# A change to a kernel

A Trainium2 kernel in raw Bass. Each change is traced through the code before it is run; then its result is given, and at the end why.

## The inputs

From the reference program:

~~~python
D_MODEL = 2048
BATCH = 1
SEQ = 256
DEPTH = 1
D_RNN = 2048
RNN_HEADS = 16
RNN_BLOCK = D_RNN // RNN_HEADS
CONV_WIDTH = 4
LRU_C = 8.0
MLA_HEADS = 16
Q_LORA = 512
KV_LORA = 512
QK_NOPE = 128
QK_ROPE = 64
V_HEAD = 128
ROPE_THETA = 10000.0
Q_BLOCK = 128
PEER_HEADS = 8
N_KEYS = 128
N_EXPERTS = N_KEYS * N_KEYS
D_KEY = 256
PEER_TOPK = 16
PEER_CHUNK = 128
DN_ALPHA = (2.0 * DEPTH) ** 0.25
DN_BETA = (8.0 * DEPTH) ** -0.25
LN_EPS = 1e-5
RMS_EPS = 1e-6
IN_WIDTHS = (D_RNN, D_RNN, Q_LORA, KV_LORA, QK_ROPE, D_MODEL, D_MODEL)
IN_COLS = sum(IN_WIDTHS)
IN_SPLITS = tuple(int(v) for v in np.cumsum(IN_WIDTHS)[:-1])
kernel_name = "hybrid_rglru_mla_peer_deepnorm_adaln"
~~~

The reference program's inputs, by name, type and shape:

~~~text
x: float32 [1, 256, 2048]
c: float32 [1, 2048]
positions: int32 [1, 256]
w_ada: float32 [1, 2048, 12288]
b_ada: float32 [1, 12288]
w_in: float32 [1, 2048, 9280]
conv_w: float32 [1, 4, 2048]
conv_b: float32 [1, 2048]
w_rg_a: float32 [1, 16, 128, 128]
b_rg_a: float32 [1, 2048]
w_rg_x: float32 [1, 16, 128, 128]
b_rg_x: float32 [1, 2048]
rg_lambda: float32 [1, 2048]
w_rnn_out: float32 [1, 2048, 2048]
q_norm_g: float32 [1, 512]
w_uq: float32 [1, 512, 3072]
kv_norm_g: float32 [1, 512]
w_ukv: float32 [1, 512, 4096]
w_mla_out: float32 [1, 2048, 2048]
w_o: float32 [1, 2048, 2048]
ln1_g: float32 [1, 2048]
ln1_b: float32 [1, 2048]
peer_wq: float32 [1, 2048, 2048]
peer_keys: float32 [1, 2, 128, 128]
peer_u: float32 [1, 16384, 2048]
peer_v: float32 [1, 16384, 2048]
ln2_g: float32 [1, 2048]
ln2_b: float32 [1, 2048]
~~~

## The kernel

This version passes the check below. Parts that the changes do not touch are left out, as marked.

~~~python
import math
from contextlib import ExitStack
import numpy as np
import concourse.bass as bass
from concourse import mybir
F32 = mybir.dt.float32
F32R = mybir.dt.float32r
U32 = mybir.dt.uint32
I32 = mybir.dt.int32
ALU = mybir.AluOpType
ACT = mybir.ActivationFunctionType
AX_X = mybir.AxisListType.X
P = 128
D = 2048
S = 256
NT = S // P
KT = D // P
# ... lines 18 to 22 left out
PH, NK, TOPK = 8, 128, 16
# ... lines 24 to 34 left out
RING = 4
B_QC, B_KVC, B_XR, B_G, B_G2, B_RNN, B_MLA, B_O, B_WQ, B_END = 0, 1, 2, 10, 12, 18, 22, 26, 30, 34
ADA_UNITS = 2 * KT
SLOT_BASE = ADA_UNITS // RING - B_XR
# ... lines 39 to 41 left out
K_ID, K_MASK, K_ROT, K_IOTA, K_INVF, K_ONES, K_END = 0, 128, 512, 640, 656, 657, 785
# ... lines 43 to 66 left out
def layouts(a):
# ... lines 68 to 74 left out
    out = {
# ... lines 76 to 86 left out
        "keysT": a["peer_keys"][0].transpose(2, 0, 1).reshape(P, 2 * NK),
# ... lines 88 to 109 left out
def build(nc, t, out):
    with ExitStack() as ctx:
        def sem(name):
            return ctx.enter_context(nc.semaphore(name))
        with nc.sbuf_tensor("front", [P, FRONT], F32) as front, nc.sbuf_tensor("arena", [P, ARENA], F32) as arena:
# ... lines 115 to 118 left out
        ps = ctx.enter_context(nc.psum_tensor("ps", [P, 8, 512], F32))
        R_RING, R_MODS, R_PADA = 0, 8192, 16384
        R_HT, R_WORK, R_HG, R_G, R_OT, R_SM = 0, 4096, 14336, 18432, 26624, 30720
        def at(off, n):
            return arena[:, off:off + n]
        def infront(off, n):
            return front[:, off:off + n]
# ... lines 126 to 132 left out
        ring = [infront(R_RING + UNIT * s, UNIT) for s in range(RING)]
        ring3 = [r.rearrange("p (t c) -> p t c", t=4) for r in ring]
        mods = [infront(R_MODS + D * i, D) for i in range(4)]
        pada = [infront(R_PADA + D * i, D) for i in range(2)]
        hT = at3(R_HT, KT, S)
# ... lines 138 to 143 left out
        ones = cst[:, K_ONES:K_ONES + P]
# ... lines 145 to 172 left out
        W = R_WORK
# ... lines 174 to 193 left out
        half_flat = [infront(R_MODS + 3 * D + 1024 * i, 1024) for i in range(2)]
# ... lines 195 to 197 left out
        o_acc2 = R_MODS + 4096
# ... lines 199 to 204 left out
        def quad(off, j):
            return infront(off + S * j, S)
        x1 = [at(W + D * i, D) for i in range(NT)]
        h2 = [at(W + 2 * D + D * i, D) for i in range(NT)]
        keysT = at3(W + 8448, 2, P)
        stage, cand, onehot = at(W + 9216, 2 * NK), at3(W + 9472, TOPK, TOPK), at3(W + 9728, 2 * TOPK, TOPK)
# ... lines 211 to 227 left out
        def by_tile(part):
            return part.rearrange("p (k s) -> p k s", k=KT)
# ... lines 230 to 233 left out
        wslot3 = [w.rearrange("p (t c) -> p t c", t=4) for w in wslot]
        ln_cols = colA[:, 0:2 * KT]
        g_col, b_col = colA[:, 32:32 + KT], colA[:, 48:48 + KT]
# ... lines 237 to 242 left out
        qT = [at3(R_G + KT * S + 1024 * i, 4, S) for i in range(2)]
# ... lines 244 to 248 left out
        in_ring = [sem(f"in_ring{i}") for i in range(RING)]
# ... lines 250 to 253 left out
        in_wq = {u: sem(f"in_wq{u}") for u in (4, 5, 6, 7, 8, 9, 10, 15)}
        half_done, score0_done, half_ok, h2T1_out = (sem(n) for n in ("half_done", "score0_done", "half_ok", "h2T1_out"))
# ... lines 256 to 260 left out
        mod_used, col_ok = sem("mod_used"), sem("col_ok")
        in_u = [sem(f"in_u{i}") for i in range(8)]
        in_v = [sem(f"in_v{i}") for i in range(8)]
        dve_s, act_s, pool_s = sem("dve_self"), sem("act_self"), sem("pool_self")
        rope_ok = sem("rope_ok")
        pool_gate, dve_gate = sem("pool_gate"), sem("dve_gate")
# ... lines 267 to 269 left out
        acc_ok, modc_done, hT_ok = (sem(n) for n in ("acc_ok", "modc_done", "hT_ok"))
        unit_used, out_act, out_dve = (sem(n) for n in ("unit_used", "out_act", "out_dve"))
# ... lines 272 to 279 left out
        var_ok, std1_ok, h2T_done, h2T_out = (sem(n) for n in ("var_ok", "std1_ok", "h2T_done", "h2T_out"))
        sc_done, sc_out, stage_ok, best_ok, gexp_ok, topk_ok, zero_ok = (sem(n) for n in (
            "sc_done", "sc_out", "stage_ok", "best_ok", "gexp_ok", "topk_ok", "zero_ok"))
        shift_ok, norm_ok, norm1_ok = sem("shift_ok"), sem("norm_ok"), sem("norm1_ok")
# ... lines 284 to 292 left out
        def _(sp):
            sp.dma_start(at(o_par, P + 24 + 6 * KT), t["par"]).then_inc(in_par, 16)
            def ada(j, i, first):
                for s in range(RING):
                    if not first:
                        sp.wait_ge(ada_used, i * 8 + (16 * j + 2 * (s - 3)))
                    sp.dma_start(ring[s], t["ada_first"][bass.ds(i * (RING * P) + (8 * j + s) * P, P), :]).then_inc(in_ring[s], 16)
# ... lines 300 to 318 left out
            def units(w, g, b):
                for s in range(RING):
                    sp.wait_ge(unit_used, b * RING + (s - 3))
                    sp.dma_start(ring[s], t[w][bass.ds(g * (RING * P) + s * P, P), :]).then_inc(in_ring[s], 16)
            sp.dma_start(at(R_G, LT * HEADS * ROPE), t["w_uqr"]).then_inc(in_uqr, 16)
            sp.wait_ge(ada_used, 2 * ADA_UNITS)
            for s in range(RING):
                sp.dma_start(ring[s][:, 0:1024], half_unit(1, s)).then_inc(in_ring[s], 16)
# ... lines 327 to 335 left out
            def unit_load(b, s):
                sp.wait_ge(unit_used, 4 * b + s - 3)
                sp.dma_start(ring[s], input_unit(b, s)).then_inc(in_ring[s], 16)
# ... lines 339 to 359 left out
            for b in range(B_XR + 3 + HEADS // 2, B_RNN):
                for s in range(RING):
                    unit_load(b, s)
            with sp.Fori(0, 4) as g:
                units("w_rnn_out_u", g, g + B_RNN)
            sp.dma_start(at(W + 8448, 2 * NK), t["keysT"]).then_inc(in_keys, 16)
# ... lines 366 to 369 left out
            sp.dma_start(ln_cols, t["ln1_c"]).then_inc(in_ln_cols, 16)
            with sp.Fori(2, 4) as g:
                units("w_mla_out_u", g, g + B_MLA)
            sp.wait_ge(unit_used, 4 * (B_RNN + 4))
            for i, n in enumerate(("ln1_g", "ln1_b")):
                sp.dma_start(ln1[i], bass.AP(t[n].tensor, t[n].offset, [[0, P], [1, D]])).then_inc(in_ln1, 16)
            with sp.Fori(0, 4) as g:
                units("w_o_u", g, g + B_O)
            def query_weights(u, landed):
# ... lines 379 to 391 stand in the diff
            query_weights(15, in_wq[15])
            for s in range(RING):
                sp.wait_ge(unit_used, 4 * B_WQ + s + 6)
                query_weights(11 + s, in_wq[5 + s])
            sp.wait_ge(sc_done, 4)
            for i, n in enumerate(NORM_ROWS):
                sp.dma_start(norm_rows[i:i + 1, :], t[n]).then_inc(in_rows, 16)
            for T in range(NT):
                for c in range(4):
# ... lines 401 to 404 left out
        def _(pool):
# ... lines 406 to 420 left out
            for e in range(TOPK):
# ... lines 422 to 428 left out
                elif s >= 4:
                    pool.wait_ge(unit_used, 4 * B_WQ + s - 3)
                pool.indirect_dma_start(uslot[s], None, t["peer_u"][0], bass.IndirectOffsetOnAxis(arena[:, o_idx + e:o_idx + e + 1].bitcast(U32), 0)
                                        ).then_inc(in_u[s], 16)
            def index_group(ix, H, e):
                pool.sem_inc(pool_gate, 1)
                me.do(pool.tensor_copy(ix[:, e % 8:e % 8 + GROUP], arena[:, bass.ds(H * TOPK + (o_idx + e), GROUP)].bitcast(U32)))
                me.wait()
                pool.sem_inc(pool_gate, 1)
# ... lines 438 to 451 left out
            def first_v(s):
                pool.wait_ge(unit_used, 4 * B_WQ + (10, 12, 13, 14, 15, 16, 16, 16)[s])
# ... lines 454 to 502 left out
        def _(pe):
            def mm(o, l, r, start, stop, **k):
                return pe.matmul(o, l, r, start=start, stop=stop, skip_group_check=True, **k)
            pe.wait_ge(in_cst, 16)
            def unit(b, s):
                o = psblock(b).rearrange("p b (h c) -> p (b h) c", h=2)
                pe.wait_ge(in_ring[s], 16 * (b + SLOT_BASE))
                w = ring[s][:, 0:1024].rearrange("p (t c) -> p t c", t=4)
                for k in range(4):
                    kt = 4 * s + k
                    for m in (2, 3):
                        last = mm(o[:, m, :], w[:, k, (m - 2) * P:(m - 1) * P], hT[:, kt, :], kt == 0 and m % 2 == 0, kt == KT - 1)
                last.then_inc(unit_used, 1)
            def early_half(j):
                pe.wait_ge(in_head[j % 2], 16 * (j // 2 + 1))
                for k in range(4):
                    kt = 4 * j + k
                    for m in range(2):
                        last = mm(ps[:, 5, m * S:(m + 1) * S], half_w[j % 2][:, k, m * P:(m + 1) * P], hT[:, kt, :], kt == 0 and m == 0, kt == KT - 1)
                last.then_inc(halves_used, 1)
            def ada_columns(j):
                pe.wait_ge(acc_ok, j + 1)
                for h in range(2):
                    for k in range(4):
                        o = S + 8 * j + 4 * h + k
                        last = mm(ps[:, 4, o:o + 1], acc[:, j, h, k * P:(k + 1) * P], ones[:, 0:1], j == 0 and h == 0 and k == 0, True)
                last.then_inc(modc_done, 1)
            def early_unit(j, c):
# ... lines 531 to 533 left out
                for k in range(4):
                    kt = 4 * j + k
                    for m in range(4):
                        last = mm(o[:, m, :], early_w[i][:, k, m * P:(m + 1) * P], hT[:, kt, :], kt == 0 and m % 2 == 0, kt == KT - 1)
                last.then_inc(unit_used, 1)
            ada_columns(0)
            for j in range(4):
# ... lines 541 to 544 left out
                for kt in range(4 * j, 4 * j + 4):
                    last = mm(ps[:, 4, 0:S], krw[:, kt, :], hT[:, kt, :], False, kt == KT - 1)
# ... lines 547 to 553 left out
            mm(ps[:, 4, 0:S], cst[:, K_ROT:K_ROT + P], krraw, True, True).then_inc(krot_done, 1)
            for i in range(2):
                pe.wait_ge(sq_ok, i + 1)
                for k in range(LT):
                    last = mm(ps[:, 6 + i, 0:S], ones, sq2[i][:, k, :], k == 0, k == LT - 1)
                last.then_inc(ssq_done, 1)
            pe.wait_ge(out_act, B_XR)
# ... lines 561 to 564 left out
            for g in range(4):
                if g == 1:
                    pe.wait_ge(std_ok, 2)
                for a in range(2):
                    for k in range(LT):
                        last = mm(ps[:, 4 + g, a * S:(a + 1) * S], uqr[:, k, (2 * g + a) * P:(2 * g + a + 1) * P], qcT[:, k, :], k == 0, k == LT - 1)
                last.then_inc(q_done, 1)
            unit(B_XR + 1, 1)
            for g in range(4):
                pe.wait_ge(q_out, g + 1)
                mm(ps[:, 4 + g, :], cst[:, K_ROT:K_ROT + P], at(o_qr + 512 * g, 512), True, True).then_inc(q_rot, 1)
# ... lines 576 to 579 left out
            def queries(h):
                b = h % 2
                pe.wait_ge(in_head[b], 32 * (h // 2 + 2))
                if h and h % 4 == 0:
                    pe.wait_ge(col_ok, h // 4)
                for k in range(LT):
                    mm(ps[:, 4, 0:S], uq[b][:, k, 0:NOPE], qcT[:, k, :], k == 0, k == LT - 1)
                for k in range(LT):
                    last = mm(ps[:, 4, S:2 * S], uk[b][:, k, :], kvT[:, k, :], k == 0, k == LT - 1)
# ... lines 589 to 596 left out
                for k in range(LT):
                    last = mm(ps[:, 7, 0:2 * VH], kvT[:, k, T * P:(T + 1) * P], uv[:, k, :], k == 0, k == LT - 1)
# ... lines 599 to 606 left out
            def scores_of(h):
# ... lines 608 to 613 left out
                half = slice(h % 2 * ROPE, (h % 2 + 1) * ROPE)
                qro = at(o_qr + S * (h // 2), S)
                for T in range(NT):
                    o = ps[:, 5, T * P:(2 * T + 1) * P]
                    n = (T + 1) * P
                    mm(o, qn[:, T * P:(T + 1) * P], kn[:, 0:n], True, False)
                    last = mm(o, qro[half, T * P:(T + 1) * P], krT[half, 0:n], False, True)
                last.then_inc(h_s, 1)
            def values(h):
                pe.wait_ge(h_tout, h + 1)
                pe.wait_ge(h_vout, min(h + 2, HEADS))
                mm(ps[:, 7, S:S + P], vv[h][:, 0, :], pT[:, 0, :], True, True)
                mm(ps[:, 7, S + P:2 * S], vv[h][:, 0, :], pT[:, 1, :], True, False)
                mm(ps[:, 7, S + P:2 * S], vv[h][:, 1, :], pT[:, 2, :], False, True).then_inc(h_o, 1)
            def gate(g, k):
                if k == 0:
                    pe.wait_ge(in_wg, 32 * (g + 1))
                    pe.wait_ge(xc_ok, g + 1)
                    pe.wait_ge(out_act, 2 * g + B_XR + 2)
                else:
                    pe.wait_ge(gates_out, 2 * g + 1)
# ... lines 635 to 643 stand in the diff
                i = 4 * (b - B_SPLIT) + s
                hi, lo = by_tile(S_HT[0]), by_tile(S_HT[1])
                wl = wlo[s].rearrange("p (t c) -> p t c", t=4)
                wh = [w.rearrange("p (t c) -> p t c", t=2) for w in head_high(i)]
                pe.wait_ge(slo_ok, min(i, 3) + 1)
                pe.wait_ge(wlo_ok, i + 1)
                for k in range(4):
                    kt = 4 * s + k
                    for m in range(0 if b >= B_G else 4):
                        cols = slice(m * P, (m + 1) * P)
                        mm(o[:, m, :], wh[k // 2][:, k % 2, cols], hi[:, kt, :], kt == 0 and m % 2 == 0, False)
                        mm(o[:, m, :], wh[k // 2][:, k % 2, cols], lo[:, kt, :], False, False)
                        last = mm(o[:, m, :], wl[:, k, cols], hi[:, kt, :], False, kt == KT - 1)
                    for T in range(NT if b >= B_G else 0):
                        rows, ot = slice(T * P, (T + 1) * P), psblock(b)[:, T, :]
                        mm(ot, hi[:, kt, rows], wh[k // 2][:, k % 2, :], kt == 0, False)
                        mm(ot, hi[:, kt, rows], wl[:, k, :], False, False)
                        last = mm(ot, lo[:, kt, rows], wh[k // 2][:, k % 2, :], False, kt == KT - 1)
                last.then_inc(unit_used, 1)
            for h in range(HEADS):
# ... lines 664 to 668 left out
                if s == 0:
                    pe.wait_ge(out_act, b - 1)
# ... lines 671 to 679 left out
                if n == 3:
                    pe.wait_ge(mod_used, KT * (g + 1))
                    mod_columns(ada_acc, 0)
# ... lines 683 to 689 left out
            def split_blocks(b0, src, evac, ready, first=0, rounds=2, between=None, behind=None):
                hi, lo = by_tile(src[0]), by_tile(src[1])
                with pe.Fori(first, rounds) as g:
                    for k2 in range(2):
# ... lines 694 to 697 left out
                        for s in range(RING):
# ... lines 699 to 702 left out
                            for k in range(4):
                                kt = 4 * s + k
                                start, end = kt == 0, kt == KT - 1
                                for T in range(NT):
                                    rows = slice(T * P, (T + 1) * P)
                                    mm(o[:, T, :], hi[:, kt, rows], wh[:, k, :], start, False)
                                    mm(o[:, T, :], hi[:, kt, rows], wl[:, k, :], False, False)
                                    last = mm(o[:, T, :], lo[:, kt, rows], wh[:, k, :], False, end)
                            last.then_inc(unit_used, 1)
                            if behind is not None:
                                behind(k2, s)
            def modulation(ch):
                pe.wait_ge(col_ok, 6 if ch == 3 else 5)
                if ch:
                    pe.wait_ge(mod_ok, ch)
                for kt in range(KT):
# ... lines 719 to 728 stand in the diff
            def attended_blocks(first, rounds, behind):
                split_blocks(B_MLA, S_OT, lambda g, k: pe.wait_ge(out_dve, g * 2 + (5 + k)),
                             first=first, rounds=rounds, ready=lambda s: pe.wait_ge(slo_ok, 12), behind=behind)
            def output_blocks(first, rounds, behind=None):
                split_blocks(B_O, S_MIX, lambda g, k: pe.wait_ge(out_dve, g * 2 + (9 + k)),
                             first=first, rounds=rounds, ready=lambda s: pe.wait_ge(slo_ok, 12 + s + 1), behind=behind)
            def late_sums(n):
                pe.wait_ge(h_oout, HEADS)
                late_columns(n)
# ... lines 738 to 740 left out
            pe.wait_ge(out_act, B_RNN)
            split_blocks(B_RNN, S_HG, lambda g, k: pe.wait_ge(out_dve, g * 2 + (1 + k)), ready=lambda s: pe.wait_ge(slo_ok, 8))
# ... lines 743 to 758 left out
            def behind_second(k, s):
                if k == 0 and s == 1:
                    pe.wait_ge(mod_ok, 3)
                    mixed_columns(1)
                if k == 1 and s == 1:
                    mixed_columns(2)
            def behind_output(k, s):
                if k == 0 and s == 1:
                    mixed_columns(3)
# ... lines 768 to 778 stand in the diff
                    last = pe.transpose(ps[:, 4 + c, a * P:(a + 1) * P], x1[T][:, (4 * c + a) * P:(4 * c + a + 1) * P], ident)
                last.then_inc(h2T_done, 1)
            def query_unit(u, half=(0, 1, 2, 3), depth=(0, 1, 2, 3)):
                b, s = B_WQ + u // RING, u % RING
                o = psblock(b).rearrange("p b (h c) -> p (b h) c", h=2)
                if 11 <= u < 15:
                    pe.wait_ge(in_wq[u - 6], 32)
                elif u in in_wq:
                    pe.wait_ge(in_wq[u], 16)
                else:
                    pe.wait_ge(in_ring[s], 16 * (B_WQ + SLOT_BASE))
                for k in depth:
                    kt = 4 * s + k
                    for m in half:
# ... lines 793 to 838 stand in the diff
                        scores(b - 1)
            scores(3)
            pe.sem_inc(pv_done, 2 * GROUP)
            def products(H, T, count=TOPK, end=False):
                for e in range(count):
                    q = e % (2 * GROUP)
                    pe.wait_ge(in_v[q], H * 32 + 16 * (e // (2 * GROUP) + 1))
                    pe.wait_ge(diag_ok, H * TOPK + (e + 1))
                    for j in range(4):
                        last = mm(ps[:, 4 * T + j, :], diag[q], vslot[q][:, j * 512:(j + 1) * 512], False, end and e == TOPK - 1)
                    last.then_inc(pv_done, 1)
            def last_products(H, T, count):
                pe.wait_ge(diag_ok, H * TOPK + TOPK)
                for e in range(TOPK - count, TOPK):
                    pe.wait_ge(in_v[e % 8], H * 32 + 32)
                for j in range(4):
                    for e in range(TOPK - count, TOPK):
                        last = mm(ps[:, 4 * T + j, :], diag[e % 8], vslot[e % 8][:, j * 512:(j + 1) * 512], False, e == TOPK - 1)
                    last.then_inc(y_done, 1)
            def row_broadcast(n):
                pe.wait_ge(in_rows, 64)
                pe.wait_ge(*((ln2_rows_ok, 1) if n == 3 else (rows_need, n + 1)))
                for j in range(4):
                    last = mm(ps[:, j, :], ident[0:4, n:n + 1].to_broadcast([4, P]), norm_rows[:, j * 512:(j + 1) * 512], True, True)
                last.then_inc(rows_ok, 1)
            pe.wait_ge(zero_ok, 1)
            for T in range(NT):
                pe.wait_ge(*((out_act, B_RNN + 5) if T == 0 else (mod_ok, 4)))
                for j in range(4):
                    mm(ps[:, 4 * T + j, :], zeros, zeros4, True, False)
# ... lines 869 to 878 left out
                if T == 0:
                    products(PH - 1, T, end=True)
                    pe.wait_ge(pv_done, 2 * GROUP + EXPERTS)
                    pe.sem_inc(y_done, 4)
                else:
                    products(NT * PH - 1, T, count=TOPK - 2)
                    last_products(NT * PH - 1, T, 2)
        @block.scalar
        def _(act):
# ... lines 888 to 895 left out
            A(lt[1], lt[0], ACT.Exp, scale=-1.0).then_inc(y_ok, 1)
            act.wait_ge(r_ok, 1)
            A(pt[3], pt[2], ACT.Sin).then_inc(sin_ok, 1)
            A(pt[4], pt[2], ACT.Sin, scale=0.5).then_inc(sin_ok, 1)
            def latent(b, off, bank):
                act.wait_ge(unit_used, 10 + b)
                A(at(off, 1024), ps[:, bank:bank + 2, :].rearrange("p b c -> p (b c)"), ACT.Copy).then_inc(out_act, 1)
# ... lines 903 to 905 left out
            A(krraw, ps[:, 4, 0:S], ACT.Copy).then_inc(kr_out, 1)
            def channels_out(b, off, func=ACT.Copy):
                act.wait_ge(unit_used, 4 * (b + 1))
                A(off, psblock(b).rearrange("p b c -> p (b c)"), func).then_inc(out_act, 1)
            channels_out(B_XR, infront(XR, 1024))
            act.wait_ge(halves_used, 4)
            A(infront(GR, 512), ps[:, 5, :], ACT.Copy)
            for i in range(2):
                act.wait_ge(ssq_done, i + 1)
                A(rs2[i], ps[:, 6 + i, 0:S], ACT.Sqrt, bias=eps_rms, scale=1.0 / RANK).then_inc(std_ok, 1)
            act.wait_ge(hT_ok, KT)
            A(S_HT[0], at(S_HT[2], KT * S), ACT.Copy).then_inc(shi_ok, 1)
            for g in range(4):
                act.wait_ge(q_done, g + 1)
                A(at(o_qr + 512 * g, 512), ps[:, 4 + g, :], ACT.Copy).then_inc(q_out, 1)
            def head_weight(i):
                b, s = B_SPLIT + i // RING, i % RING
                act.wait_ge(in_ring[s], 16 * (b + SLOT_BASE))
# ... lines 924 to 932 left out
                A(wh[0], ring[s][:, 0:1024], ACT.Copy)
                A(wh[1], ring[s][:, 1024:2048], ACT.Copy).then_inc(whi_ok, 1)
# ... lines 935 to 937 left out
            A(infront(GR + 512, 512), ps[:, 3, :], ACT.Copy).then_inc(out_act, 1)
            def output(h):
                act.wait_ge(h_o, h + 1)
                A(at(R_OT + S * h, S), ps[:, 7, S:2 * S], ACT.Copy).then_inc(h_oout, 1)
            def probabilities(h):
# ... lines 943 to 945 left out
                A(at(W + 4736, 3 * P), ps[:, 6, 0:3 * P], ACT.Copy).then_inc(h_tout, 1)
            def gate_out(g, k):
                act.wait_ge(gates_done, 2 * g + k + 1)
                act.wait_ge(hg_ok, g)
                me.do(A(infront((RR, II)[k], 1024), ps[:, 2:4, :].rearrange("p b c -> p (b c)"), ACT.Copy))
                me.wait()
                act.sem_inc(gates_out, 1)
            def recurrence(g):
                for m in range(4):
                    me.do(A(quad(RR, m), quad(RR, m), ACT.Sigmoid, bias=ba_c[:, 4 * g + m:4 * g + m + 1]))
                for m in range(4):
                    last = A(quad(II, m), quad(II, m), ACT.Sigmoid, bias=bx_c[:, 4 * g + m:4 * g + m + 1])
                last.then_inc(in_gate_ok, 1)
                me.wait()
                for m in range(4):
                    last = A(quad(TP, m), quad(RR, m), ACT.Tanh, scale=sp4[:, 4 * g + m:4 * g + m + 1])
                last.then_inc(tanh_ok, 1)
                act.wait_ge(gelu_in, g + 1)
                A(at(GT, 1024), at(GT, 1024), ACT.Sigmoid, scale=GELU_S).then_inc(gelu_ok, 1)
                act.wait_ge(tanh_ok, g + 1)
                A(infront(TP, 1024), infront(TP, 1024), ACT.Sqrt).then_inc(sqrt_ok, 1)
                if g == 3:
                    act.wait_ge(unit_used, 4 * B_SPLIT + 26)
                for m in range(4):
                    last = A(at(R_HG + 1024 * g + S * m, S), quad(RR, m), ACT.Exp, scale=sigc[:, 4 * g + m:4 * g + m + 1])
                last.then_inc(decay_ok, 1)
            for h in range(HEADS):
# ... lines 973 to 979 left out
                A(qkn[h % 2], ps[:, 4, :], ACT.Copy).then_inc(h_qkout, 1)
                act.wait_ge(h_v, h + 1)
                A(at3(R_OT + S * (h - h % 2), 2, S)[:, :, h % 2 * VH:(h % 2 + 1) * VH], ps[:, 7, 0:2 * VH].rearrange("p (a c) -> p a c", a=2), ACT.Copy).then_inc(h_vout, 1)
# ... lines 983 to 992 left out
                A(sc[:, 0:P], sc[:, 0:P], ACT.Exp, bias=snm[:, 0:1], scale=SM_SCALE, accum_out=ssum[:, 0:1])
                A(sc[:, P:3 * P], sc[:, P:3 * P], ACT.Exp, bias=snm[:, 1:2], scale=SM_SCALE, accum_out=ssum[:, 1:2]).then_inc(h_exp, 1)
                if n == 0:
                    gate_out(g, 0)
                if n == 1:
                    channels_out(b, infront(XR, 1024)) if g < 3 else channels_out(b, at(R_G, 1024), ACT.Sigmoid)
                if n == 3:
                    channels_out(b, infront(GR + 1024 * ((g + 1) % 2), 1024)) if g < 3 else channels_out(b, at(R_G + 1024, 1024), ACT.Sigmoid)
# ... lines 1001 to 1003 left out
            def high(src):
                A(src[0], at(src[2], KT * S), ACT.Copy).then_inc(shi_ok, 1)
            def weight(g, b, s):
                act.wait_ge(in_ring[s], g * 32 + 16 * (b + SLOT_BASE))
                act.wait_ge(unit_used, g * 8 + (4 * b + s - 1))
                A(whi[s % 2], ring[s], ACT.Copy).then_inc(whi_ok, 1)
# ... lines 1010 to 1024 left out
            def branch_gate(g, b):
# ... lines 1026 to 1029 left out
                A(arena[:, bass.ds(g * 2048 + (R_G + 2048 + 1024 * k), 1024)],
                  ps[:, 2 * k:2 * k + 2, :].rearrange("p b c -> p (b c)"), ACT.Sigmoid).then_inc(out_act, 1)
            act.wait_ge(wlo_ok, 4 * (B_G2 - B_SPLIT) + 2)
            weights(B_G2, branch_gate, rounds=3)
            def modulation(ch):
                act.wait_ge(mod_done, ch + 1)
                A(mods[ch], ps[:, 4:8, :].rearrange("p b c -> p (b c)"), ACT.Copy).then_inc(mod_ok, 1)
            high(S_OT)
            modulation(0)
            weights(B_RNN)
            modulation(1)
            def mixed_high(j):
                act.wait_ge(mix_t, j + 1)
                A(split["w1"][:, 1024 * j:1024 * (j + 1)], ps[:, 4 + 2 * (j % 2):6 + 2 * (j % 2), :].rearrange("p b c -> p (b c)"), ACT.Copy).then_inc(mix_hi, 1)
# ... lines 1044 to 1059 left out
            def ln1_std(T):
                act.wait_ge(var_ok, T + 1)
                A(rstd[T][:, 0:1], mv[T][:, 1:2], ACT.Sqrt, bias=eps_ln).then_inc(std1_ok, 1)
            def norm(T, c, n):
                act.wait_ge(shift_ok, n)
                x = x1[T][:, 512 * c:512 * (c + 1)]
                A(x, x, ACT.Identity, bias=shift[T], scale=rstd[T][:, 1:2]).then_inc(norm_ok, 1)
            ln1_std(0)
            norm(0, 0, 1)
            norm(0, 1, 1)
# ... lines 1070 to 1075 stand in the diff
                act.wait_ge(best_ok, H + (ahead + 1))
                A(gexp, best, ACT.Exp, bias=negbest, accum_out=gsum).then_inc(gexp_ok, 1)
            def query(b):
                k = b % 2
                act.wait_ge(unit_used, 4 * (B_WQ + b + 1))
                if b >= 2:
                    act.wait_ge(sc_done, b - 1)
                A(at(R_G + KT * S + 1024 * k, 1024), ps[:, 2 * k:2 * k + 2, :].rearrange("p b c -> p (b c)"), ACT.Copy).then_inc(out_act, 1)
            def scores_out(b):
                act.wait_ge(sc_done, b + 1)
                for T in range(NT):
                    A(at(R_OT + D * T + 512 * b, 512), ps[:, 4 + 2 * (b % 2) + T, :], ACT.Copy).then_inc(sc_out, 1)
            def weigh(H, ahead, q):
                n, c0, c1 = ahead * (TOPK // GROUP) + q, q % 2 * GROUP, (q % 2 + 1) * GROUP
                act.wait_ge(z_ok, H * (TOPK // GROUP) + (n + 1))
                me.do(A(zs[:, c0:c1], zu[:, c0:c1], ACT.Sigmoid, scale=GELU_S))
                me.wait()
                for i in range(GROUP):
                    last = A(arena[:, bass.ds(H * TOPK + (o_gate + n * GROUP + i), 1)], zs[:, c0 + i:c0 + i + 1], ACT.Copy, scale=zg[:, c0 + i:c0 + i + 1])
                last.then_inc(a_ok, 1)
            def diagonals(H, q):
                act.wait_ge(a_ok, H * (TOPK // GROUP) + (q + 3))
                for i in range(GROUP):
                    e = q * GROUP + i
# ... lines 1100 to 1118 stand in the diff
            A(at(R_G + KT * S + 512, 512), ps[:, 1, :], ACT.Copy).then_inc(out_act, 1)
            scores_out(0)
            act.wait_ge(sc_out, 6)
            act.wait_ge(topk_ok, 1)
            stage_scores(0, 1)
            weigh(0, 0, 0)
            weigh(0, 0, 1)
            gate_exp(0, 1)
            query(1)
# ... lines 1128 to 1157 left out
            def ln2_std(T):
                act.wait_ge(var_ok, T + 3)
                A(rstd[T][:, 0:1], mv[T][:, 1:2], ACT.Sqrt, bias=eps_ln).then_inc(std1_ok, 1)
            last = NT * PH - 1
            def ln2_row(n, dst):
                act.wait_ge(rows_ok, n + 1)
                A(dst, ps[:, 0:4, :].rearrange("p b c -> p (b c)"), ACT.Copy).then_inc(ln2_rows_ok, 1)
# ... lines 1165 to 1194 left out
        def _(dve):
# ... lines 1196 to 1206 left out
            def softplus():
# ... lines 1208 to 1211 left out
                dve.sem_inc(y_need, 1)
# ... lines 1213 to 1233 left out
            def angles():
# ... lines 1235 to 1247 left out
                src = pt[1]
                for c in (c1, c2, c3):
                    me.do(STT(pt[2], pt[3], -c, src, ALU.mult, ALU.add))
                    me.wait()
                    src = pt[2]
                me.do(TS(pt[2], pt[2], 3.1415925, -3.1415925, ALU.min, ALU.max))
                me.wait()
                dve.sem_inc(r_ok, 1)
# ... lines 1256 to 1261 left out
            for j in range(4):
                part = at(R_G + KT * S + 1024 * j, 1024)
                for kt in range(KT):
                    i, s = kt // 8, kt // 2 % RING
                    if kt % 2 == 0:
                        dve.wait_ge(in_ring[s], j * 32 + 16 * (i + 1))
                    raw = ring[s][:, kt % 2 * 1024:(kt % 2 + 1) * 1024]
                    if kt:
                        dve.wait_ge(ada_used, j * KT + kt)
                        STT(part, raw, cact[:, kt:kt + 1], part, ALU.mult, ALU.add).then_inc(ada_used, 1)
                    else:
                        TS(part, raw, cact[:, 0:1], None, ALU.mult).then_inc(ada_used, 1)
                dve.wait_ge(ada_used, j * KT + KT)
                dve.sem_inc(acc_ok, 1)
                dve.wait_ge(modc_done, j + 1)
# ... lines 1277 to 1289 left out
            for i, lat in enumerate((qcT, kvT)):
                dve.wait_ge(out_act, i + 1)
# ... lines 1292 to 1330 left out
            dve.sem_inc(rope_ok, 1)
            def convolve(g):
                dve.wait_ge(out_act, 2 * g + B_XR + 1)
# ... lines 1334 to 1336 left out
                for d in range(1, CONV):
                    me.wait()
                    for m in range(4):
                        o, x = infront(XC + S * m + d, S - d), infront(xr + S * m, S - d)
# ... lines 1341 to 1343 left out
                dve.sem_inc(xc_ok, 1)
            gt = at(GT, 1024)
            ii, tp, xc = (infront(o, 1024) for o in (II, TP, XC))
            def gelu_argument(g):
                dve.wait_ge(out_act, 2 * g + B_XR + 2)
                gr = infront(GR + 1024 * (g % 2), 1024)
# ... lines 1350 to 1364 left out
            def scan(g):
                qq, gr = at(R_HG + 1024 * g, 1024), infront(GR + 1024 * (g % 2), 1024)
# ... lines 1367 to 1372 left out
                me.do(TT(qq, xc, gt, ALU.mult))
                me.wait()
                dve.sem_inc(hg_ok, 1)
            def modulate(g, first, last):
                for kt in range(first, last):
                    i = KT * g + kt
                    dve.wait_ge(in_ada[i % 3], 16 * (i // 3 + 1))
                    if kt:
                        dve.wait_ge(mod_used, i)
# ... lines 1382 to 1391 stand in the diff
                TT(src[1][:, o:o + w], at(src[2] + o, w), src[0][:, o:o + w].bitcast(F32), ALU.subtract).then_inc(slo_ok, 4 if j is None else 1)
            def low_channels(j):
                dve.wait_ge(unit_used, 4 * (B_XR + 1) + j + 1)
                low(S_HT, 1, j)
            def head_weight(i):
                s, wh = i % RING, head_high(i)
                dve.wait_ge(whi_ok, i + 1)
                for j in range(2):
                    part = slice(1024 * j, 1024 * (j + 1))
                    last = TT(wlo[s][:, part], ring[s][:, part], wh[j].bitcast(F32), ALU.subtract)
# ... lines 1402 to 1405 left out
            def first_weight(s):
                dve.wait_ge(in_ring[s], 16 * (B_G2 + SLOT_BASE))
# ... lines 1408 to 1421 left out
            for h in range(HEADS):
# ... lines 1423 to 1446 left out
                if n == 3:
# ... lines 1448 to 1451 left out
                    columns(g, 1)
# ... lines 1453 to 1482 left out
            def chunk_rows(g, i):
                part = front[:, bass.ds(g * 1024 + o_acc2, 1024)]
                for kt in (2 * i, 2 * i + 1):
                    dve.wait_ge(in_ada2[kt % 4], g * 64 + 16 * (kt // 4 + 1))
                    if kt:
                        dve.wait_ge(mod_used, g * KT + (4 * KT + kt))
                        STT(part, ada_raw2[kt % 4], cact[:, kt:kt + 1], part, ALU.mult, ALU.add).then_inc(mod_used, 1)
                    else:
                        TS(part, ada_raw2[0], cact[:, 0:1], None, ALU.mult).then_inc(mod_used, 1)
            last_part = infront(o_acc2 + 3 * 1024, 1024)
# ... lines 1493 to 1496 left out
            evac_steps = {B_G2: 0, B_RNN: 1, B_MLA: 2, B_O: 6}
            dve.sem_inc(out_dve, 2)
# ... lines 1499 to 1502 left out
            two_blocks(2, B_G2, lambda g, b: None, None, chunk_rows, between=lambda: columns(4, 2))
# ... lines 1504 to 1506 left out
            def gated(j, g, b):
# ... lines 1508 to 1511 left out
                dve.sem_inc(out_dve, 1)
            def mixed(g, b):
# ... lines 1514 to 1516 left out
                dve.sem_inc(mix_ok, 1)
            def mixed_low(j):
                cols = slice(1024 * j, 1024 * (j + 1))
# ... lines 1520 to 1525 left out
            weights(B_RNN, lambda g, b: gated(0, g, b), extra=last_rows)
# ... lines 1527 to 1530 left out
            def gated_out(g, b):
# ... lines 1532 to 1537 left out
                dve.sem_inc(out_dve, 1)
# ... lines 1539 to 1546 left out
            def joined_affine(g, i):
# ... lines 1548 to 1554 left out
                    me.wait()
                    me.do(TT(mods[1], mods[1], ln_t, ALU.add))
                if i == 5:
                    me.do(TT(mods[2], mods[2], ln1[0], ALU.mult))
                if i == 6:
                    dve.wait_ge(in_ln_cols, 16)
                    me.do(TT(g_col, ln_cols[:, 0:KT], modc[:, 4 * KT:5 * KT], ALU.mult))
                    me.do(TT(b_col, ln_cols[:, KT:2 * KT], modc[:, 4 * KT:5 * KT], ALU.mult))
                    me.wait()
                    me.do(TT(b_col, b_col, modc[:, 3 * KT:4 * KT], ALU.add))
# ... lines 1565 to 1571 stand in the diff
            residual(1, B_O)
            weight(0, B_O + 3, 2)
            weight(0, B_O + 3, 3)
            def last_gate(T):
                me.do(TT(wo_t[1][:, T * 512:(T + 1) * 512], ps[:, 2 + T, :], mods[0][:, 1536:2048], ALU.mult))
                me.wait()
            def last_stats(T):
                xs = x1[T][:, 1536:2048]
                me.do(STT(xs, xs, ALPHA, wo_t[1][:, T * 512:(T + 1) * 512], ALU.mult, ALU.add))
                me.wait()
# ... lines 1582 to 1584 left out
            def last_scale(T):
                dve.wait_ge(std1_ok, T + 1)
                me.do(V.reciprocal(rstd[T][:, 1:2], rstd[T][:, 0:1]))
                me.wait()
                TS(shift[T], mv[T][:, 0:1], rstd[T][:, 1:2], -1.0, ALU.mult, ALU.mult).then_inc(shift_ok, 1)
            dve.wait_ge(unit_used, 4 * B_WQ)
            last_gate(0)
            last_stats(0)
            last_gate(1)
            dve.sem_inc(out_dve, 1)
# ... lines 1595 to 1602 stand in the diff
                    last = TS(hT[:, kt, 0:P], ps[:, 4 + c, a * P:(a + 1) * P], g_col[:, kt:kt + 1], b_col[:, kt:kt + 1], ALU.mult, ALU.add)
                last.then_inc(h2T_out, 1)
            for c in range(4):
                xs = x1[1][:, 512 * c:512 * (c + 1)]
                TS(xs, xs, rstd[1][:, 1:2], shift[1], ALU.mult, ALU.add).then_inc(norm1_ok, 1)
            def topk(H):
                top_halves(H)
                top_pairs()
                experts(H)
                expert_gates(H)
            halves = [(stage[:, a * NK:(a + 1) * NK], tops[:, a * TOPK:(a + 1) * TOPK], topi[:, a * TOPK:(a + 1) * TOPK]) for a in range(2)]
            pairs = [(cand.rearrange("p a b -> p (a b)"), best, bestj)]
            def hold():
                me.wait()
                dve.sem_inc(dve_gate, 1)
            def top16(lots):
                for v, vo, io in lots:
                    me.do(V.max(vo[:, 0:8], v))
                hold()
                for v, vo, io in lots:
                    me.do(V.max_index(io[:, 0:8], vo[:, 0:8], v))
                hold()
                for v, vo, io in lots:
                    me.do(V.match_replace(v, vo[:, 0:8], v, -3.0e38))
                hold()
                for v, vo, io in lots:
                    me.do(V.max(vo[:, 8:16], v))
                hold()
# ... lines 1631 to 1639 stand in the diff
                me.wait()
                me.do(V.tensor_copy(topf, topi))
                hold()
                top16(pairs)
                TS(negbest, best[:, 0:1], -1.0, None, ALU.mult).then_inc(best_ok, 1)
            def experts(H):
                me.wait()
                me.do(TS(ranki[:, 0:TOPK], bestj, 4, None, ALU.logical_shift_right))
                me.do(TS(ranki[:, TOPK:], bestj, 15, None, ALU.bitwise_and))
# ... lines 1649 to 1658 left out
                me.wait()
                STT(arena[:, bass.ds(H * TOPK + o_idx, TOPK)].bitcast(U32), keyf[:, 0:TOPK], float(NK), keyf[:, TOPK:], ALU.mult, ALU.add
                    ).then_inc(topk_ok, 1)
            def expert_gates(H):
                dve.wait_ge(gexp_ok, H + 1)
                me.do(V.reciprocal(ginv, gsum))
                me.wait()
                me.do(TS(arena[:, bass.ds(H * TOPK + o_gate, TOPK)], gexp, ginv, None, ALU.mult))
            def affine(T):
                me.do(TT(h2[T], x1[T], mods[2], ALU.mult))
                me.wait()
                me.do(TT(h2[T], h2[T], mods[1], ALU.add))
# ... lines 1671 to 1677 stand in the diff
            def gelu_of(H, q):
                c0, c1 = q % 2 * GROUP, (q % 2 + 1) * GROUP
                dve.wait_ge(dots_done, H * TOPK + (q * GROUP + 3 * GROUP))
                z, u = zraw[:, c0:c1], zu[:, c0:c1]
                me.do(TT(u, z, z, ALU.mult))
                me.do(TT(zg[:, c0:c1], z, arena[:, bass.ds(H * TOPK + (o_gate + q * GROUP), GROUP)], ALU.mult))
                me.wait()
                me.do(TS(u, u, GELU_C, 1.0, ALU.mult, ALU.add))
                me.wait()
                TT(u, u, z, ALU.mult).then_inc(z_ok, 1)
            for e in range(TOPK):
# ... lines 1689 to 1691 left out
                dve.wait_ge(in_u[s], 16 * (first_u[:e + 1].count(s)))
# ... lines 1693 to 1708 left out
            def normalized(T):
                dve.wait_ge(var_ok, T + 3)
                for c in range(4):
                    cs = slice(512 * c, 512 * (c + 1))
# ... lines 1713 to 1723 left out
            def chunk(c):
                return slice(512 * c, 512 * (c + 1))
# ... lines 1726 to 1728 left out
            def sums_read():
# ... lines 1730 to 1733 left out
                dve.sem_inc(rows_need, 1)
            def norm_row(n, op):
# ... lines 1736 to 1739 left out
                dve.sem_inc(rows_need, 1)
# ... lines 1741 to 1785 left out
~~~

## The check

Each version is built for the chip and then run in the instruction-level simulator with its race detector on. The run must end, and the outputs must be finite and agree with the reference within bounds. A version can fail by a data race, a semaphore race, a deadlock, NaN or inf, wrong values, a read of memory that it has not written, or a refusal by the build. The simulator fills memory that was never written with NaN and refuses most reads of bytes that still belong to an earlier tile. The race detector takes semaphore waits and drains, with what follows from them, as order. Queue order serves between TensorE's matmuls and transposes, except in the row-tile case below; on another engine it does not order a compute instruction's write after an earlier compute instruction's read, whatever the distance. It also counts as data races, when nothing orders them, two engines on one PSUM bank and 32-partition quadrant, reads included; two matmuls from different row tiles of one tiling mode into one bank and quadrant; and two Pool instructions in which different Q7 cores both read or both write the same 16 partitions, the cores being counted from each operand's start partition. A wait on an engine's compute instruction covers its earlier compute instructions. Most reads of SBUF or PSUM bytes last written under another tensor's name are refused, padding included.

## Change 1, to the kernel above

~~~diff
--- before.py
+++ after.py
@@ -379,13 +379,13 @@
                 sp.dma_start(wslot[u], t["peer_wq_u"][u * P:(u + 1) * P, :]).then_inc(landed, 16)
             sp.wait_ge(slo_ok, 16)
             query_weights(9, in_wq[9])
-            sp.wait_ge(modc_done, 12)
-            query_weights(10, in_wq[10])
             for s in range(RING):
                 sp.wait_ge(unit_used, 4 * B_WQ + s - 3)
                 query_weights(s, in_ring[s])
             for u in (4, 5, 7, 8):
                 query_weights(u, in_wq[u])
+            sp.wait_ge(modc_done, 12)
+            query_weights(10, in_wq[10])
             sp.wait_ge(out_dve, 14)
             query_weights(6, in_wq[6])
             sp.wait_ge(unit_used, 4 * B_WQ + 5)
@@ -635,9 +635,9 @@
                 for m in range(4):
                     last = mm(ps[:, 2 + m // 2, (m % 2) * S:(m % 2 + 1) * S], wg[:, k, m, :], quad(XC, m), True, True)
                 last.then_inc(gates_done, 1)
-            def mod_columns(src, part):
+            def mod_columns(src, part, bank=4):
                 for k in range(8):
-                    last = mm(ps[:, 4, 8 * part + k:8 * part + k + 1], src[:, k * P:(k + 1) * P], ones[:, 0:1], True, True)
+                    last = mm(ps[:, bank, 8 * part + k:8 * part + k + 1], src[:, k * P:(k + 1) * P], ones[:, 0:1], True, True)
                 last.then_inc(modc_done, 1)
             def head_unit(b, s):
                 o = psblock(b).rearrange("p b (h c) -> p (b h) c", h=2)
@@ -719,10 +719,10 @@
                     last = mm(ps[:, 4 + kt // 4, kt % 4 * P:(kt % 4 + 1) * P],
                               arena[:, o_mod + (2 + ch) * KT + kt:o_mod + (2 + ch) * KT + kt + 1].to_broadcast([P, P]), ident, True, True)
                 last.then_inc(mod_done, 1)
-            def late_columns(n):
+            def late_columns(n, bank=4):
                 for i in range(2):
                     pe.wait_ge(mod_used, (n + i + 1) * KT)
-                    mod_columns(infront(o_acc2 + 1024 * (n + i - 4), 1024), i)
+                    mod_columns(infront(o_acc2 + 1024 * (n + i - 4), 1024), i, bank)
             def branch_blocks(first, rounds, between=None):
                 split_blocks(B_G2, S_HT, lambda g, k: pe.wait_ge(out_act, g * 2 + (B_G2 + k - 1)),
                              first=first, rounds=rounds, between=between, ready=lambda s: pe.wait_ge(slo_ok, s + 1))
@@ -768,11 +768,11 @@
             attended_blocks(0, 1, behind_first)
             attended_blocks(1, 2, behind_second)
             output_blocks(0, 1, behind_output)
-            late_columns(6)
             output_blocks(1, 2)
             pe.wait_ge(in_keys, 16)
             pe.wait_ge(mod_ok, 3)
-            pe.wait_ge(col_ok, 6)
+            pe.wait_ge(out_dve, 13)
+            late_columns(6, bank=1)
             def normed_tile(c, T):
                 pe.wait_ge(norm_ok if T == 0 else norm1_ok, c + 1)
                 for a in range(4):
@@ -793,46 +793,58 @@
                         last = mm(o[:, m, :], wslot3[u][:, k, m * P:(m + 1) * P], hT[:, kt, :], kt == 0 and m % 2 == 0, kt == KT - 1)
                 return last
             def query_half(s, T):
-                pe.wait_ge(h2T_out if T == 0 else h2T1_out, s + 1)
+                pe.wait_ge(h2T1_out, s + 3)
                 for k in range(4):
                     kt = 4 * s + k
                     for m in range(2):
                         last = mm(ps[:, 0, m * S + T * P:m * S + (T + 1) * P], wslot3[s][:, k, m * P:(m + 1) * P], hT[:, kt, T * P:(T + 1) * P],
                                   kt == 0 and m == 0, kt == KT - 1)
                 return last
+            def first_half(m, s):
+                if m == 0:
+                    pe.wait_ge(in_ring[s], 16 * (B_WQ + SLOT_BASE))
+                    pe.wait_ge(*((h2T_out, s + 1) if s < 2 else (h2T1_out, s - 1)))
+                for k in range(4):
+                    kt = 4 * s + k
+                    last = mm(ps[:, 0, m * S:m * S + P], wslot3[s][:, k, m * P:(m + 1) * P], hT[:, kt, 0:P], kt == 0 and m == 0, kt == KT - 1)
+                return last
+            def first_scores(m):
+                pe.wait_ge(*((half_ok, 1) if m == 0 else (out_act, B_RNN + 1)))
+                mm(ps[:, 2, m * P:(m + 1) * P], qT[0][:, m, 0:P], keysT[:, m, :], True, True).then_inc(score0_done, 1)
             def scores(b):
                 k = b % 2
                 pe.wait_ge(out_act, B_RNN + 2 + b)
                 pe.wait_ge(sc_out, 2 * b + 2)
                 if b == 0:
-                    pe.wait_ge(half_ok, 1)
+                    pe.wait_ge(half_ok, 2)
                 for T in range(NT):
                     for q in range(4):
                         last = mm(ps[:, 4 + 2 * k + T, q * P:(q + 1) * P], qT[k][:, q, T * P:(T + 1) * P], keysT[:, q % 2, :], True, True)
                 last.then_inc(sc_done, 1)
             for c in range(4):
                 normed_tile(c, 0)
-            pe.wait_ge(out_dve, 13)
             for s in range(RING):
-                pe.wait_ge(*((in_ring[s], 16 * (B_WQ + SLOT_BASE))))
-                last = query_half(s, 0)
+                last = first_half(0, s)
             last.then_inc(half_done, 1)
+            first_half(1, 0)
+            first_half(1, 1)
+            pe.wait_ge(out_dve, 14)
+            first_scores(0)
+            first_half(1, 2)
+            first_half(1, 3).then_inc(half_done, 1)
             normed_tile(0, 1)
-            pe.wait_ge(out_dve, 14)
-            pe.wait_ge(out_act, B_RNN + 1)
-            for q in range(2):
-                last = mm(ps[:, 2, q * P:(q + 1) * P], qT[0][:, q, 0:P], keysT[:, q, :], True, True)
-            last.then_inc(score0_done, 1)
+            first_scores(1)
             for c in range(1, 4):
                 normed_tile(c, 1)
             for s in range(RING):
                 last = query_half(s, 1)
             last.then_inc(half_done, 1)
+            pe.wait_ge(col_ok, 6)
             query_unit(0, (2, 3)).then_inc(unit_used, 1)
             for s in range(1, RING):
                 query_unit(s, (2, 3)).then_inc(unit_used, 1)
             for b in range(1, 4):
-                pe.wait_ge(*((stage_ok, 1) if b == 1 else (out_act, B_RNN + b)))
+                pe.wait_ge(*((stage_ok, 2) if b == 1 else (out_act, B_RNN + b)))
                 for s in range(RING):
                     query_unit(RING * b + s).then_inc(unit_used, 1)
                     if s == 0:
@@ -1070,6 +1082,12 @@
             ln1_std(1)
             norm(0, 2, 1)
             norm(0, 3, 1)
+            for c in (2, 3):
+                act.wait_ge(h2T_done, c + 1)
+                for kt in range(4 * c, 4 * c + 4):
+                    a = kt % 4
+                    last = A(hT[:, kt, 0:P], ps[:, 4 + c, a * P:(a + 1) * P], ACT.Identity, bias=b_col[:, kt:kt + 1], scale=g_col[:, kt:kt + 1])
+                last.then_inc(h2T1_out, 1)
             def stage_scores(H, ahead):
                 A(stage, arena[:, bass.ds(H * (2 * NK) + (R_OT + ahead * 2 * NK), 2 * NK)], ACT.Copy).then_inc(stage_ok, 1)
             def gate_exp(H, ahead):
@@ -1100,19 +1118,23 @@
                     act.wait_ge(pv_done, H * TOPK + (e + 1))
                     A(diag[e % 8], ident, ACT.Copy, scale=arena[:, bass.ds(H * TOPK + (o_gate + e), 1)]).then_inc(diag_ok, 1)
             act.sem_inc(sc_out, 4)
-            def half_out(T):
-                act.wait_ge(half_done, T + 1)
-                return A(qT[0][:, 0:2, T * P:(T + 1) * P], ps[:, 0, :].rearrange("p (m s) -> p m s", m=2)[:, :, T * P:(T + 1) * P], ACT.Copy)
-            half_out(0).then_inc(out_act, 1)
-            act.wait_ge(score0_done, 1)
-            A(stage, ps[:, 2, 0:2 * NK], ACT.Copy).then_inc(stage_ok, 1)
+            def half_out(n, m, T):
+                act.wait_ge(half_done, n)
+                return A(qT[0][:, m, T * P:(T + 1) * P], ps[:, 0, :].rearrange("p (m s) -> p m s", m=2)[:, m, T * P:(T + 1) * P], ACT.Copy)
+            def first_stage(m):
+                act.wait_ge(score0_done, m + 1)
+                A(stage[:, m * NK:(m + 1) * NK], ps[:, 2, m * NK:(m + 1) * NK], ACT.Copy).then_inc(stage_ok, 1)
+            half_out(1, slice(0, 1), 0).then_inc(half_ok, 1)
+            first_stage(0)
+            half_out(2, slice(1, 2), 0).then_inc(out_act, 1)
+            first_stage(1)
             for c in range(4):
                 act.wait_ge(h2T_done, 4 + c + 1)
                 for a in range(4):
                     kt = 4 * c + a
                     last = A(hT[:, kt, P:2 * P], ps[:, 4 + c, a * P:(a + 1) * P], ACT.Identity, bias=b_col[:, kt:kt + 1], scale=g_col[:, kt:kt + 1])
                 last.then_inc(h2T1_out, 1)
-            half_out(1).then_inc(half_ok, 1)
+            half_out(3, slice(0, 2), 1).then_inc(half_ok, 1)
             gate_exp(0, 0)
             act.sem_inc(a_ok, 2)
             act.wait_ge(unit_used, 4 * (B_WQ + 1))
@@ -1382,10 +1404,10 @@
                         STT(ada_acc, ada_raw[i % 3], cact[:, kt:kt + 1], ada_acc, ALU.mult, ALU.add).then_inc(mod_used, 1)
                     else:
                         TS(ada_acc, ada_raw[i % 3], cact[:, 0:1], None, ALU.mult).then_inc(mod_used, 1)
-            def columns(n, count):
+            def columns(n, count, bank=4):
                 dve.wait_ge(modc_done, 4 + n + count)
                 c = modc[:, 2 * KT + 8 * n:2 * KT + 8 * (n + count)]
-                TT(c, c, ps[:, 4, 0:8 * count], ALU.add).then_inc(col_ok, 1)
+                TT(c, c, ps[:, bank, 0:8 * count], ALU.add).then_inc(col_ok, 1)
             def low(src, n, j=None):
                 o, w = (0, 4096) if j is None else (1024 * j, 1024)
                 dve.wait_ge(shi_ok, n)
@@ -1565,7 +1587,6 @@
             two_blocks(0, B_O, gated_out, residual, joined_affine)
             weight(0, B_O + 2, 2)
             weight(0, B_O + 2, 3)
-            columns(6, 2)
             weight(0, B_O + 3, 0)
             gated_out(1, B_O)
             weight(0, B_O + 3, 1)
@@ -1595,8 +1616,9 @@
             last_scale(0)
             last_stats(1)
             last_scale(1)
+            columns(6, 2, bank=1)
             dve.wait_ge(shift_ok, 2)
-            for c in range(4):
+            for c in range(2):
                 dve.wait_ge(h2T_done, c + 1)
                 for a in range(4):
                     kt = 4 * c + a
@@ -1631,9 +1653,15 @@
                 for v, vo, io in lots:
                     me.do(V.max_index(io[:, 8:16], vo[:, 8:16], v))
             def top_halves(H):
-                dve.wait_ge(stage_ok, H + 1)
-                dve.sem_inc(dve_gate, 1)
-                top16(halves)
+                if isinstance(H, int) and H == 0:
+                    for a in range(2):
+                        dve.wait_ge(stage_ok, a + 1)
+                        dve.sem_inc(dve_gate, 1)
+                        top16(halves[a:a + 1])
+                else:
+                    dve.wait_ge(stage_ok, H + 2)
+                    dve.sem_inc(dve_gate, 1)
+                    top16(halves)
             def top_pairs():
                 me.do(TT(cand, tops[:, 0:TOPK].unsqueeze(2).to_broadcast([P, TOPK, TOPK]),
                          tops[:, TOPK:].unsqueeze(1).to_broadcast([P, TOPK, TOPK]), ALU.add))
@@ -1671,7 +1699,7 @@
             affine(0)
             topk(0)
             affine(1)
-            dve.wait_ge(h2T1_out, 4)
+            dve.wait_ge(h2T1_out, 6)
             V.memset(zeros, 0.0).then_inc(zero_ok, 1)
             me.wait()
             dve.sem_inc(dots_done, 2 * GROUP)
~~~

### Trace

1. The diff in order.
 - SP: the load of `wslot[10]`, behind `modc_done` 12, moves after the loads of units 0-3, 4, 5, 7 and 8.
 - `mod_columns` and `late_columns` gain a `bank` argument, default 4.
 - PE: `late_columns(6)` moves after the output blocks, into bank 1, behind `out_dve` 13; the wait on `col_ok` 6 moves down to `query_unit(0, (2, 3))`.
 - PE: the T=0 query half becomes `first_half(m, s)` in bank 0; the first scores become `first_scores(m)` in bank 2, one inc of `score0_done` each; `query_half` waits `h2T1_out` s+3; `half_ok` is awaited at 1 and at 2; `stage_ok` at 2.
 - ACT: writes `hT` kt 8-15 of T=0 from banks 6 and 7, with two incs of `h2T1_out`; `half_out` is split into three reads of bank 0; `first_stage` copies `stage` in halves.
 - DVE: `columns(6, 2, bank=1)` moves after `last_scale(1)`; it writes `hT` only for c 0 and 1; `top_halves(0)` works in two halves; later ones wait `stage_ok` H+2; the final wait is `h2T1_out` 6.

2. SP order. Can `modc_done` 12 stall SP? Units 0-3 wait `unit_used` 117 to 120, which the output blocks reach. `late_columns` then needs `in_keys` (issued earlier on SP), `mod_ok` 3, `out_dve` 13 and `mod_used`, none of which depends on unit 10. `modc_done` counts 4 from `ada_columns` and 8 from chunks 0-7, so 12 is the last. No cycle there. The addresses of `wslot` are left out; unit 10 keeps its guard.

3. Bank 1 for the late columns. Block B_O+2 = 28 used banks 0-1, since `last_gate` reads block 29 from `ps[:, 2 + T, :]`. `out_dve` starts at 2, then RNN ends at 6, MLA at 10, and output blocks give 11, 12, 13, 14. So 13 means block 28 has been read out. `columns(6, 2, bank=1)` reads columns 0-15 after `modc_done` 12. The next PE write to bank 1 is `query_unit(0, (2, 3))`, behind `col_ok` 6. Every column matmul is a lone start=True one, so cleared bits in the bank cost nothing. Ordered.

4. Does moving DVE's `columns(6, 2)` starve the affine columns? It fills `modc` 32+48 = 80 to 96, the chunk 5KT..6KT. `g_col` and `b_col` use 3KT to 5KT. `modulation(3)` uses 5KT and waits `col_ok` 6. Nothing earlier among the printed lines needs it.

5. ACT's new `hT` writes. Operands: ACT may read PSUM banks 6 and 7 and write SBUF, with [P,1] scale and bias. Is `g_col` visible to ACT? `joined_affine` wrote it on DVE, then `last_scale(0)` has `me.wait()` before its `shift_ok` inc, and ACT's `norm(0, 0, 1)` waits `shift_ok` 1. `last_stats(1)` is covered by `ln1_std(1)`, which waits `var_ok` 2. The transposes need `norm_ok` 1 to 4, all incremented by ACT before its new wait on `h2T_done` 3. No cycle, and the bytes are ready.

6. Counts of `h2T1_out`: ACT gives 1, 2 for T=0, then 3 to 6 for T=1. `first_half(0, 2)` waits 1, `first_half(0, 3)` waits 2; s=0, 1 wait `h2T_out` 1, 2. `query_half` waits 3 to 6. DVE waits 6. All agree.

7. Accumulation bits in bank 0. `first_half(0, 0)`, k=0, has `kt == 0 and m == 0`, so start=True clears the bank's bits. The m=0 matmuls set columns 0-127 only. `first_half(1, 0)` at kt=0 has start=False and finds columns 256-383 clear, so it overwrites. `query_half(0, 1)` clears again when T=0's sums are complete; data stay. Values hold.

8. Bank 0 between engines. ACT runs `half_out(1, slice(0, 1), 0)`: it waits `half_done` 1 and reads `ps[:, 0, :]`, m=0, columns 0-127, all 128 partitions. PE raises `half_done` to 1 on the last matmul of `first_half(0, 3)`. Its next instructions are `first_half(1, 0)` and `first_half(1, 1)`. Do these wait for ACT's read? In `first_half` both waits stand under `if m == 0:`, so m=1 issues none. Eight matmuls write `ps[:, 0, 256:384]`, the same bank and all four quadrants. The first wait that ACT's read can satisfy is in `first_scores(0)`: `half_ok` 1, after those eight, with `out_dve` 14 just before it and also after them.

9. Does some other edge order them? ACT's read needs `half_done` 1, set before the eight; the eight need nothing from that read; `half_done` 2 comes later. So a TensorE write and a ScalarE read of one bank and quadrant are unordered. Disjoint columns do not help: the Trainium skill's PSUM page states that a different address in the same bank and quadrant still collides, and measured it with disjoint columns. The check counts this as a data race. The earlier code had PE go to bank 4 and wait `out_act` before returning to bank 0. This fault is on every schedule.

10. Remaining places. `first_half(1, 2)` and `(1, 3)` follow `half_ok` 1, so the first read is done; ACT's second read waits `half_done` 2 and PE then goes to bank 4 and waits `out_act` B_RNN+1. Bank 2: `first_scores(0)` is behind `out_dve` 14; `first_scores(1)` follows `out_act`, incremented after `first_stage(0)` on ACT, which that wait covers. `stage`: DVE's first half is disjoint from ACT's second-half write. `half_ok` reaches 2 with the third `half_out`; `stage_ok` is 2 after the first topk, so H+2 fits.

11. Forecast: counts, bits and progress close. The unordered pair on bank 0, ACT's first `half_out` against PE's `first_half(1, 0)` and `(1, 1)`, is certain and should be reported as a PSUM bank conflict.

Verdict before the run: it fails with a data race (chance of passing: 4 in 100).

### Result

The version failed with a data race.

~~~text
RaceCondition: Single-core race (core 0)
READ(arena) without proper synchronization with prior op WRITE(arena) which is Activation instruction #357, but this READ is only synchronized with Activation instructions through #356.
Prior Instruction I-8029 : ACT Activation wait:S[shift_ok]>=1 out=[dt.float32@arena_set+5120:[[32520, 128], [1, 512]]] in=[dt.float32@arena_set+5120:[[32520, 128], [1, 512]], dt.float32@arena_set+31875:[[32520, 128], [1, 1]], dt.float32@arena_set+31872:[[32520, 128], [1, 1]], 0] func=ActivationFunctionType.Identity  update:S[norm_ok]++1
Current Instruction I-10367 : DVE TensorTensor out=[dt.float32@arena_set+8192:[[32520, 128], [1, 2048]]] in=[dt.float32@arena_set+4096:[[32520, 128], [1, 2048]], dt.float32@front_set+12288:[[20480, 128], [1, 2048]]] op=AluOpType.mult  update:S[dve_self]++1
~~~

## Trying a fix

The read is DVE's `affine(0)`: output at 8192 is `h2[0]`, input at 4096 is `x1[0]`, and front 12288 is `mods[2]`. The write at 5120, length 512, is ACT's `norm(0, 2, 1)`, instruction #357. DVE is ordered only through #356, `ln1_std(1)`, by `std1_ok` 2 in `last_scale(1)`. Formerly DVE's `range(4)` loop waited `h2T_done` 3 and 4, whose transposes follow `norm_ok` 3 and 4; `range(2)` drops that order, while `affine(0)` still precedes `topk(0)`. The repair must order both late norms before the read: `norm_ok` 4 does so without waiting for PE. The message does not show the bank 0 conflict of steps 8 and 9; it also stands, so `half_ok` 1 must precede `first_half(1, 0)`.

~~~diff
--- before.py
+++ after.py
@@ -827,4 +827,5 @@
                 last = first_half(0, s)
             last.then_inc(half_done, 1)
+            pe.wait_ge(half_ok, 1)
             first_half(1, 0)
             first_half(1, 1)
@@ -1697,4 +1698,5 @@
                 me.wait()
                 me.do(TT(h2[T], h2[T], mods[1], ALU.add))
+            dve.wait_ge(norm_ok, 4)
             affine(0)
             topk(0)
~~~

`norm_ok` reaches 4 after all four norms of `x1[0]`; for them ACT waits `shift_ok` 1 and, in `ln1_std(1)`, `var_ok` 2, and DVE raises both before this wait, so DVE cannot lock up there. `half_ok` 1 follows ACT's first bank 0 read, which needs only `half_done` 1, already raised. No count changes. The risk is a further fault hidden by this first one, in left-out lines around the moved bank 1 columns or the additional `dve_gate` increments; the printed orders close, so passing is the likelier outcome. Chance of passing: 77 in 100.

The patched version passed the check.

The pass confirms that both waits together close the reported race and leave nothing that the check refuses; the bank 0 wait was not tested alone, and the patched version was not run on a chip. The patch cures the fault. It gives up the overlap of `first_half(1, 0)` and `first_half(1, 1)` with ACT's first read of bank 0. A wait for `h2T_done` 4 before `affine(0)` would also order the norms, but through PE.

## Why change 1 failed

A semaphore wait on an engine's compute instruction covers that instruction and its earlier compute ones, not later ones, by the check's rule. Before the change DVE inherited the late norms through PE's transposes. A chip can be harmed too: the Trainium skill's architecture page calls unsynchronised concurrent access a real hazard, and DVE could read raw values. Whether the late norms would finish first on a chip was not tried.

For bank 0 the rule is the check's on two engines in one bank and quadrant; the earlier code kept PE out until `out_act` had counted ACT's read.

The trace in hindsight. The outcome was reached by a wrong cause. Step 8 decided for bank 0; the message names an SBUF read in `affine(0)`. Step 11's "should be reported as a PSUM bank conflict" is false: the report is DVE's read of `x1[0]` against an ACT write of `arena`. Step 1 noted that DVE "writes `hT` only for c 0 and 1", but no step listed the removed waits for `h2T_done` 3 and 4.

The bank 0 overlap of steps 8 and 9 follows from the printed lines, but no run shows it reported; the patched version orders it with `half_ok` 1. Step 3's bank for block 28 rests partly on a left-out line of `split_blocks`.

To carry over. When a change shortens a loop and hands its last trips to another engine, list the waits that go with those trips and check which later reads on the old engine relied on them, here `affine(0)` reading all of `x1[0]`.
